# A change to a kernel

A Trainium2 kernel in raw Bass. Each change is traced through the code before it is run; then its result is given, and at the end why.

## The inputs

From the reference program:

~~~python
D_MODEL = 1024
BATCH = 1
SEQ = 256
DEPTH = 1
DEC_BATCH = 8
DEC_SEQ = 1
PAST_LEN = 256
PAGE_SIZE = 128
H_A = 4
DK_A = 128
DV_A = 128
W_A = H_A * DV_A
HGRN_CHUNK = 64
H_B = 4
DK_B = 64
DV_B = 2 * DK_B
QK_B = H_B * 2 * DK_B
W_B = H_B * DV_B
Q_BLOCK = 128
NEG_INF = -1e30
N_EXPERTS = 32
TOP_K = 4
D_FF = D_MODEL
SWIGLU_LIMIT = 7.0
SWIGLU_ALPHA = 1.702
MOE_BLOCK = 128
EPS = 1e-6
IN_SPLITS = (W_A, 2 * W_A, 3 * W_A, 4 * W_A, 4 * W_A + QK_B, 4 * W_A + 2 * QK_B,
             4 * W_A + 2 * QK_B + W_B, 4 * W_A + 2 * QK_B + W_B + D_MODEL)
D_IN = 4 * W_A + 2 * QK_B + W_B + 2 * D_MODEL
kernel_name = 'hgrn2_diffattn_moe_decoder_step'
~~~

The reference program's inputs, by name, type and shape:

~~~text
x_prompt: float32 [1, 256, 1024]
x_sample: float32 [8, 1, 1024]
cache_k: float32 [1, 20, 128, 4, 128]
cache_v: float32 [1, 20, 128, 4, 128]
state_hgrn: float32 [1, 8, 4, 128, 128]
page_table: int32 [8, 2]
c_prompt: float32 [1, 1024]
c_sample: float32 [8, 1024]
w_mod: float32 [1, 1024, 6144]
b_mod: float32 [1, 6144]
g_pre_mix: float32 [1, 1024]
g_post_mix: float32 [1, 1024]
g_pre_ffn: float32 [1, 1024]
g_post_ffn: float32 [1, 1024]
w_in: float32 [1, 1024, 5632]
hgrn_lb: float32 [2, 512]
g_hgrn: float32 [1, 4, 128]
lam_q1: float32 [1, 64]
lam_k1: float32 [1, 64]
lam_q2: float32 [1, 64]
lam_k2: float32 [1, 64]
g_subln: float32 [1, 128]
w_proj_a: float32 [1, 512, 1024]
w_proj_b: float32 [1, 512, 1024]
w_out: float32 [1, 1024, 1024]
w_router: float32 [1, 1024, 32]
b_router: float32 [1, 32]
w_gate_up: float32 [1, 32, 1024, 2048]
b_gate_up: float32 [1, 32, 2048]
w_down: float32 [1, 32, 1024, 1024]
b_down: float32 [1, 32, 1024]
~~~

## The kernel

This version passes the check below. Parts that the changes do not touch are left out, as marked.

~~~python
# ... lines 1 to 3 stand in the diff
import concourse.bass as bass
from concourse import mybir
F32 = mybir.dt.float32
BF16 = mybir.dt.bfloat16
I32 = mybir.dt.int32
U32 = mybir.dt.uint32
ALU = mybir.AluOpType
ACT = mybir.ActivationFunctionType
AX = mybir.AxisListType.X
P = 128
D = 1024
KC = D // P
TP = 256
NS = 8
T = TP + NS
NCH = 3
# ... lines 20 to 27 left out
E = 32
TOPK = 4
M = 32
MAXB = E + T * TOPK // M + 1
LIMIT = 7.0
ALPHA = 1.702
SIG_MAX = 1.0 / (1.0 + math.exp(-ALPHA * LIMIT))
EPS = 1e-6
LAM_INIT = 0.2
# ... lines 37 to 46 stand in the diff
                ("sbias", PAST + 1), ("pair", 32), ("selt", NS), ("maps", 2), ("lamc", 2), ("valid", 2)]
CONST = {}
_at = 0
for _n, _w in CONST_WIDTHS:
    CONST[_n] = (_at, _w)
    _at += _w
NCONST = _at
def constants():
    c = np.zeros((P, NCONST), np.float32)
    def put(name, a):
        at, w = CONST[name]
        c[: a.shape[0], at:at + w] = a
    p = np.arange(P)
    put("ident", np.eye(P))
    put("ones", np.ones((P, P)))
# ... lines 62 to 92 left out
UNITS = [("sc", i) for i in range(4)]
_mods = [("mod", g, k) for g in (1, 2) for k in range(KC)]
MODS_AFTER = 4 * [0] + 4 * [1] + 6 * [2] + 8 * [0]
for _i, _u in enumerate(IN_ORDER):
    for _half in range(2):
        UNITS.append(("in", _u, _half))
        _n = MODS_AFTER[2 * _i + _half]
# ... lines 100 to 103 left out
AUX_ORDER = ["vt"] + [f"xt{k}" for k in range(KC)] + """
# ... lines 105 to 108 left out
AUX_ORDER += "lp sm0 lc sm1 xs rt2 xa0 xa1 l0 rt0 xb0 xb1 l1 rt1".split()
CHUNKS = [2, 0, 1]
AUX = {n: i for i, n in enumerate(AUX_ORDER)}
PROJ_ORDER = [n for u in IN_ORDER for n in IN_NAMES[u]]
PROJ = {n: i for i, n in enumerate(PROJ_ORDER)}
NPROJ = len(PROJ_ORDER)
def build(nc, a, o):
    ctx = ExitStack()
    with ctx:
        def sb(name, shape, dt=F32):
            return ctx.enter_context(nc.sbuf_tensor(name, shape, dt))
        sems = {}
        def S(name):
# ... lines 122 to 128 stand in the diff
        at = 12 * SLOT
        for n, w in (("x", NCH * D), ("gates", 2 * KC * T), ("agT", H * T), ("va", 2 * W), ("vb", 2 * W), ("vas", W),
                     ("vbs", W), ("lamv", 256), ("cT", KC * 32), ("vrows", P), ("VTs", 72), ("VT", P)):
            low[n] = big[:, at:at + w]
            at += w
        assert at <= 9 * UNIT, at
        x = low["x"].rearrange("p (c d) -> p c d", c=NCH)
# ... lines 136 to 141 left out
        lamv = low["lamv"].rearrange("p (i n) -> p i n", i=4)
        cT = low["cT"].rearrange("p (k r) -> p k r", k=KC)
# ... lines 144 to 153 stand in the diff
        tok = sb("tok", [P, W])
        biases = sb("biases", [96, 2 * D], BF16)
        sel = sb("sel", [96, E], BF16)
        zeros = sb("zeros", [96, P], BF16)
        small = sb("small", [P, 672])
        A1 = sb("A1", [P, KC, 9])
        SH1 = sb("SH1", [P, KC, 9])
        A2 = sb("A2", [P, KC, 9])
        SH2 = sb("SH2", [P, KC, 9])
        tab = sb("tab", [1, E + 2], I32)
        used_tab = sb("used_tab", [1, E], I32)
        pgt = sb("pgt", [1, NS * NPG], I32)
# ... lines 166 to 169 left out
        def C(name, rows=P):
            at, w = CONST[name]
# ... lines 172 to 182 left out
        at = base + 4096 + H * T
        KT_ = late[:, at:at + H * T].rearrange("p (h t) -> p h t", h=H)
        ET_rows = late_tile(6, 2 * W).rearrange("p (c n) -> p c n", c=2)
        pa_tile = [late[:, base + 4096:base + 4096 + SLOT].rearrange("p (h n) -> p h n", h=H),
# ... lines 187 to 216 left out
        sh_pieces = late[:, 0:4 * SLOT].rearrange("p (i k n) -> p i k n", i=4, k=2)
# ... lines 218 to 222 left out
        wr = sb("wr", [P, KC, E])
# ... lines 224 to 238 left out
        at = 0
        for n, w in (("ssq", 3), ("rs", 3), ("lb", 12), ("omlb", 4), ("lam", 8), ("egl", 16), ("nm", 16),
                     ("l", 16), ("r", 16), ("snm", 1), ("sl", 1), ("sr", 1), ("top", 24), ("idx", 24),
                     ("idf", 24), ("ge", 12), ("gs", 3), ("gr", 3), ("g", 12), ("grel", 12),
                     ("nb", 32), ("incl", 32), ("cmp", 32), ("first", NCH), ("y2", 6), ("vaT", 32), ("vbT", 32),
                     ("osa", 32), ("osb", 32), ("gsl", 1), ("coef", 1), ("s2", 6), ("rs2", 3), ("lcon", 2 * E)):
            sm[n] = (at, w)
            at += w
        assert at <= 672, at
        def sv(n, lo=0, hi=None, rows=P, r0=0):
            s, w = sm[n]
            return small[r0:rows, s + lo:s + (w if hi is None else hi)]
        mo = {}
# ... lines 252 to 266 stand in the diff
        mask = cst[:, dead + 896:dead + 992].rearrange("p (c e) -> p c e", c=NCH)
        lg = cst[:, dead + 992:dead + 1088].rearrange("p (c e) -> p c e", c=NCH)
        picked = cst[:, dead + 1088:dead + 1472].rearrange("p (c k e) -> p c k e", c=NCH, k=TOPK)
        place = mo["Pm"].rearrange("p (c e) -> p c e", c=NCH)
        mo["eqG"] = cst[:, dead + 1088:dead + 1472]
        mo["Pg"] = cst[:, dead + 512:dead + 608]
        x1_last = modf[:, 0:D]
        squares = cst[:, dead:dead + 512]
        ffn_scale = [(0, 768, attf), (768, D, C("sbias")[:, 0:256])]
# ... lines 276 to 282 stand in the diff
            return tile[32 * j + 32 - NS:32 * j + 32, :].rearrange("t (u w) -> t u w", u=4)
        def own_cols_of(rows, j):
            return rows.rearrange("t (u g w) -> t g u w", u=4, g=4)[:, j]
        def x1_of(c):
            return x1_last if c == 1 else G[:, 1, :]
# ... lines 288 to 305 stand in the diff
            return PB[5 + (AUX[name] + 1) % 3]
        rows_of = [P, P, NS]
        def after_unit(n):
            u = UNITS[n]
            if u[0] == "mod":
# ... lines 311 to 313 left out
            if u[0] == "in" and u[1] == FIRST:
                return "aux_full", AUX["r4"] + 1
# ... lines 316 to 324 left out
        @block.sync
# ... lines 326 to 343 stand in the diff
                             (vrows[VC + 8:VC + 72, :], a["c_sample"].rearrange("a (k p) -> (a k) p", p=P)),
                             (cst[:, 0:P + E], a["consts"][:, 0:P + E])):
                sp.dma_start(dst, src).then_inc(S("small_loaded"), 16)
            sp.dma_start(x[:, 0:2, :], a["x_prompt"][0].rearrange("(c p) d -> p c d", p=P)).then_inc(S("x_loaded"), 16)
            for n, u in enumerate(UNITS):
                if n >= 4:
                    sem, value = after_unit(n - 4)
                    sp.wait_ge(S(sem), value)
# ... lines 352 to 354 left out
                if u[0] == "mod":
                    src = wmod[:, u[2], u[1] * 2048:(u[1] + 1) * 2048]
                elif u[0] == "sc":
                    src = wmod[:, 2 * u[1]:2 * u[1] + 2, D:2 * D]
                    dst = dst.rearrange("p (k n) -> p k n", k=2)
                elif u[0] == "in":
                    src = win[:, :, u[1] * 512 + u[2] * 256:u[1] * 512 + (u[2] + 1) * 256]
                    dst = dst.rearrange("p (k n) -> p k n", k=KC)
                elif u[0] == "pb":
# ... lines 364 to 368 left out
                    dst = dst.rearrange("p (k n) -> p k n", k=2)
# ... lines 370 to 376 stand in the diff
                    load_unit(0)
                    sp.wait_ge(S("out_stored"), 32)
                    sp.wait_ge(S("oa_gated"), 1)
                    load_unit(8)
            sp.wait_ge(S("merge_full"), 2 * KC)
            sp.wait_ge(S("st_stored"), 16)
            for h in range(2):
                sp.wait_ge(S(f"s0_{h}_stored"), 32)
            for n in range(1, 4):
                load_unit(n)
            sp.wait_ge(S("merge_free"), 2 * KC)
            load_unit(7)
            load_unit(6)
            sp.wait_ge(S("wo_half_used"), 1)
            load_unit(4)
            sp.wait_ge(S("yo_full"), 5)
            load_unit(5)
            sp.wait_ge(S("x_spilled"), 16 * 5)
            sp.wait_ge(S("h2_ready"), 2)
# ... lines 396 to 416 stand in the diff
                cols = slice(j * 256, (j + 1) * 256)
                sp.dma_start(x1r[32 * j:32 * j + NS, 2, 0:256], x_spill[TP:T, cols]).then_inc(S("x1_back"), 16)
                sp.dma_start(g2r[32 * j:32 * j + NS, 1, 0:256], g_rows[1, 1:9, cols]).then_inc(S("g2_loaded"), 16)
            for j in range(2):
                sp.wait_ge(S("final_ready"), 3)
                sp.dma_start(o[1][:, 0, j * 256:(j + 1) * 256], outr[32 * j:32 * j + NS, 2, 0:256]
                             ).then_inc(S("samples_stored"), 16)
            sp.wait_ge(S("samples_stored"), 64)
        @block.gpsimd
        def _(pool):
            pool.dma_start(pgt[0:1, :], a["page_table"].rearrange("(a b) n -> a (b n)", a=1)).then_inc(S("pg_loaded"), 16)
            pool.dma_start(mod[0:4, 0, :].rearrange("j (s n) -> j s n", s=2),
# ... lines 429 to 435 stand in the diff
                pool.dma_start(mod[32 * j:32 * j + 9, 1:3, :], src).then_inc(S("bmod_loaded"), 16)
            for i, n in enumerate(("lam_q1", "lam_k1", "lam_q2", "lam_k2")):
                pool.dma_start(lamv[:, i, :], bass.AP(a[n].tensor, 0, [[0, P], [1, 64]])).then_inc(S("lam_loaded"), 16)
            pool.dma_start(bias_f[:, 0:2 * D], a["b_gate_up"][0]).then_inc(S("bias_loaded"), 16)
            for j in range(4):
                g = a["g_post_mix"] if j < 2 else a["g_post_ffn"]
                src = bass.AP(g.tensor, (j % 2) * 512, [[0, 32], [1, 512]])
                pool.dma_start(gpost[32 * j:32 * j + 32, :], src).then_inc(S("gpost_loaded"), 16)
            for j in range(2):
                src = bass.AP(a["g_pre_ffn"].tensor, j * 512, [[0, 32], [1, 512]])
                pool.dma_start(gpre[32 * j:32 * j + 32, :], src).then_inc(S("gpost_loaded"), 16)
            pool.dma_start(wr[:, :, :], a["w_router"][0].rearrange("(k p) e -> p k e", p=P)).then_inc(S("wr_loaded"), 16)
# ... lines 448 to 451 left out
            def pages(b, dst, cache, sem):
                for g in range(NPG):
                    page = pool.value_load(pgt[0:1, b * NPG + g:b * NPG + g + 1], min_val=0,
                                           max_val=a["cache_k"].shape[1] - 1)
# ... lines 456 to 488 left out
            for which, (g, first) in enumerate(((1, 0), (2, 2), (1, 2), (2, 0))):
                for i in range(2):
                    j = first + i
                    pool.dma_start(g_rows[which, :, i * 512:(i + 1) * 512],
                                   mod[32 * j:32 * j + 9, g, :]).then_inc(S("rows_stored"), 16)
# ... lines 494 to 499 left out
            pool.memset(wide[:, 2 * D:3 * D], 0.0).then_inc(S("zeroed"), 1)
# ... lines 501 to 517 left out
            for j in range(4):
                pool.dma_start(own_cols_of(x_spill[TP:T, :], j), own_rows(sx1, j)).then_inc(S("x_spilled"), 16)
            pool.wait_ge(S("x1_half"), 2)
            pool.dma_start(x_spill[0:P, :], x1_of(0)).then_inc(S("x_spilled"), 16)
            pool.wait_ge(S("x1_half"), 4)
            pool.dma_start(x_spill[P:TP, :], x1_last).then_inc(S("last_spilled"), 16)
            pool.wait_ge(S("cst_loaded"), 16)
# ... lines 525 to 531 stand in the diff
                                   ).then_inc(S("bdown_loaded"), 16)
        @block.tensor
        def _(pe):
            def begin(name):
                if AUX[name] >= 3:
                    pe.wait_ge(S("aux_free"), AUX[name] - 2)
                return aux(name)
            def full(mm):
                mm.then_inc(S("aux_full"), 1)
            def unit(*key):
                n = UNIT_AT[key]
                pe.wait_ge(S(f"piece{n % 4}_landed"), 16 * (n // 4 + 1))
# ... lines 544 to 553 left out
            def first_bias(bank, kind):
                pe.wait_ge(S("bmod_loaded"), 16)
                for j in range(4):
                    pe.matmul(bank[32 * j:32 * j + 32, 0:256], ident[0:4, j:j + 1].to_broadcast([4, 32]),
                              mod[0:4, 0, kind * 256:(kind + 1) * 256], start=True, stop=False,
# ... lines 559 to 562 left out
            def first_mods(bank, i, kind):
                if i == 0 and kind == 0:
                    first_bias(bank, kind)
# ... lines 566 to 572 stand in the diff
                        mm = pe.matmul(bank[32 * j:32 * j + 32, 0:256], cT[:, 2 * i + k, :], w[:, k, j * 256:(j + 1) * 256],
                                       start=False, stop=(i == 3 and k == 1))
# ... lines 575 to 581 left out
            def first_cols(name, kind):
                pe.wait_ge(S("mod_free" if kind == 0 else "sc_rows"), 1)
                bank = begin(name)
                for q in range(2):
                    mm = tr(bank[:, q * P:(q + 1) * P], mod[:, 0, kind * 256 + q * P:kind * 256 + (q + 1) * P])
# ... lines 587 to 739 left out
            def outer(pair, b):
                banks = [begin(f"ou{2 * pair + i}{b}") for i in range(2)]
                pe.wait_ge(S("aux_free"), AUX["kks"] + 1)
# ... lines 743 to 767 left out
            def out_b(h):
                bank = begin(f"ob{h}")
                pe.wait_ge(S("aux_free"), AUX[f"pt{h}"] + 1)
# ... lines 771 to 819 left out
            def logit_const_parts():
                bank = begin("lp")
                pe.wait_ge(S("wr_loaded"), 32)
                pe.wait_ge(S("aux_free"), AUX["mt1"] + 1)
# ... lines 824 to 868 left out
            def branch(name, src, first):
                for s in range(KC):
                    if first + s == 2:
                        head_sums("a", ETf)
# ... lines 873 to 879 stand in the diff
                        pe.wait_ge(S("merge_free"), i - 3)
# ... lines 881 to 888 left out
            branch("pa", OA, KC)
# ... lines 890 to 912 left out
            def samples_T():
                bank = begin("xs")
                pe.wait_ge(S("h2_ready"), 1)
# ... lines 916 to 918 left out
            def sample_logits():
# ... lines 920 to 922 left out
                for q in range(2):
                    for j in range(4):
                        at = (4 * q + j) * E
# ... lines 926 to 975 left out
            cols = [GU[:, c * E:(c + 1) * E] for c in range(NCH)]
# ... lines 977 to 982 left out
                pe.matmul(cols[c], C("ones", 32), mask[0:32, 2, :], start=True, stop=False, tile_position=(0, 0))
# ... lines 984 to 991 left out
            pe.matmul(sums, C("ones", 32), mask[0:32, 2, :], start=True, stop=False, tile_position=(0, 0))
# ... lines 993 to 995 left out
            pe.matmul(cols[1], C("tri"), mask[:, 1, :], start=False, stop=True).then_inc(S("counts_full"), 1)
            pe.matmul(sums, C("ones"), mask[:, 1, :], start=False, stop=True).then_inc(S("counts_full"), 1)
            def down_biases():
                pe.wait_ge(S("bdown_loaded"), 16 * 8)
                pe.wait_ge(S("gate_T_ready"), 1)
                for c in range(2):
                    for half in range(2):
                        for j in range(4):
                            rows = slice(32 * j, 32 * j + 32)
                            pe.matmul(acc(c, half)[rows, :], gate_T[rows, c * E:(c + 1) * E], b_down[half][rows, :],
                                      start=False, stop=False, tile_position=(32 * j, 32 * j))
                for j in range(4):
                    rows = slice(32 * j, 32 * j + 32)
# ... lines 1009 to 1011 left out
            def groups(row):
                return row.rearrange("p (t u h j c) -> p t j h u c", t=2, u=2, h=2, j=2)
            def gather():
# ... lines 1015 to 1019 left out
                for j in range(4):
                    rows = slice(32 * j, 32 * j + 32)
# ... lines 1022 to 1025 left out
            def scatter_prompt(last, chunks=(0, 1)):
                for c in chunks:
                    for half in range(2):
                        rows = slice(64 * half + 32 * c, 64 * half + 32 * c + 32)
# ... lines 1030 to 1032 left out
            def scatter_samples(last):
                for j in range(4):
                    rows = slice(32 * j, 32 * j + 32)
                    mm = pe.matmul(ACC2[32 * j:32 * j + NS, 0:256], mo["PgT"][rows, TP:T],
                                   mo["y"][rows, (j % 2) * 256:(j % 2 + 1) * 256], start=False, stop=last,
                                   tile_position=(32 * j, 32 * j))
                mm.then_inc(S("scattered"), 1)
            def gates_T():
                for c in range(2):
                    for j in range(4):
                        pe.matmul(GU[32 * j:32 * j + 32, c * P:(c + 1) * P], mo["Pg"][:, c * M:(c + 1) * M],
                                  ident, start=True, stop=True, tile_position=(0, 32 * j))
                for j in range(4):
                    mm = pe.matmul(GU[32 * j:32 * j + 32, TP:T], mo["Pg"][0:32, 2 * M:3 * M], C("selt", 32),
                                   start=True, stop=True, tile_position=(0, 32 * j))
                mm.then_inc(S("gates_turned"), 1)
            def gate_up(e, b):
                    pe.wait_ge(S("xT_ready"), b + 1)
                    pe.wait_ge(S("pgT_ready"), b + 1)
# ... lines 1052 to 1065 stand in the diff
                    pe.wait_ge(S("y_ready"), b + 1)
                    gather()
                    scatter_prompt(False)
                    scatter_samples(False)
                    pe.wait_ge(S("pg_ready"), b + 1)
                    pe.wait_ge(S("gu_free"), b + 1)
# ... lines 1072 to 1092 stand in the diff
            pe.wait_ge(S("h2_ready"), NCH)
            gather()
            pe.wait_ge(S("aux_free"), AUX["rt1"] + 1)
# ... lines 1096 to 1119 left out
            for j in range(4):
                rows = slice(64 * (j // 2), 64 * (j // 2) + 64)
# ... lines 1122 to 1125 left out
            for c in range(2):
                for half in range(2):
                    rows = slice(64 * half, 64 * half + 64)
# ... lines 1129 to 1136 left out
        def _(act):
# ... lines 1138 to 1162 left out
            for k in range(KC):
                act.wait_ge(S("aux_full"), AUX[f"xt{k}"] + 1)
                act.wait_ge(S("aux_free"), AUX[f"xt{k}"])
# ... lines 1166 to 1175 left out
            def prompt_exp(h, m):
                i = 2 * h + m
                act.wait_ge(S("s_ready"), i + 1)
                for q, (lo, hi) in enumerate(((0, P), (P, 3 * P))):
# ... lines 1180 to 1182 left out
            def take_rows(name, dst):
                for c in range(2):
                    do(act.activation(dst[:, c, :], bank(f"{name}{c}")[:, :], ACT.Copy), "proj_free")
                if name == "va":
                    act.wait_ge(S("aux_full"), AUX["vbT"] + 1)
                do(act.activation(tok[:, :], bank(f"{name}s")[:, :], ACT.Copy), "proj_free")
# ... lines 1189 to 1195 stand in the diff
            act.wait_ge(S("lam_dots"), 1)
# ... lines 1197 to 1235 left out
            act.wait_ge(S("aux_free"), AUX["ob3"] + 1)
# ... lines 1237 to 1249 left out
            act.wait_ge(S("aux_free"), AUX["na0"])
            for i in range(3):
                act.wait_ge(S("aux_full"), AUX[f"na{i}"] + 1)
# ... lines 1253 to 1260 left out
            def x1_square(c, i):
                act.wait_ge(S("x1_half"), 2 * c + i + 1)
                cols = slice(i * 512, (i + 1) * 512)
                do(act.activation(squares[:, :], x1_of(c)[:, cols], ACT.Square,
                                  accum_out=sv("s2", 2 * c + i, 2 * c + i + 1)), "squares_ready")
            def sum_root(name, c, at):
                act.wait_ge(S("squares_summed"), at)
                do(act.activation(sv(name, c, c + 1), sv(name, c, c + 1), ACT.Sqrt, scale=1.0 / D,
                                  bias=eps[:, :]), "roots_ready")
            def group_root(name, bank):
                act.wait_ge(S("aux_full"), AUX[bank] + 1)
                act.wait_ge(S("aux_free"), AUX[bank])
                do(act.activation(sv(name, 2, 3), aux(bank)[:, 0:1], ACT.Sqrt, scale=1.0 / D, bias=eps[:, :]), "samples_act")
                act.nop().then_inc(S("aux_free"), 1)
            def x1T_copy(c, i, name):
                act.wait_ge(S("aux_full"), AUX[name] + 1)
                act.wait_ge(S("aux_free"), AUX[name])
# ... lines 1278 to 1280 left out
            def parts_copy(c):
                act.wait_ge(S("aux_full"), AUX[f"l{c}"] + 1)
                act.wait_ge(S("aux_free"), AUX[f"l{c}"])
# ... lines 1284 to 1287 left out
            act.wait_ge(S("aux_full"), AUX["lp"] + 1)
            act.wait_ge(S("aux_free"), AUX["lp"])
# ... lines 1290 to 1297 left out
            act.wait_ge(S("aux_full"), AUX["xs"] + 1)
# ... lines 1299 to 1316 left out
            x1T_copy(1, 1, "xb1")
            parts_copy(1)
            act.wait_ge(S("P_ready"), 1)
            do(act.activation(places.rearrange("p c e -> p (c e)"), GU[:, 0:NCH * E], ACT.Copy), "samples_act")
            for step, c in enumerate(CHUNKS):
# ... lines 1322 to 1336 stand in the diff
            act.wait_ge(S("scattered"), nblocks + 1)
            do(act.activation(out_sq[:, 0:256], ACC2[:, 0:256], ACT.Square, accum_out=sv("y2", 4, 5)), "m2_ready")
            for c in range(2):
                act.wait_ge(S("scattered"), nblocks + 2 + c)
                for half in range(2):
                    if half:
                        act.wait_ge(S("gain_read"), 2 * c + 2)
                    do(act.activation(out_sq, acc(c, half), ACT.Square,
                                      accum_out=sv("y2", 2 * c + half, 2 * c + half + 1)), "m2_ready")
            def root(c):
                act.wait_ge(S("m2_summed"), c + 1)
                do(act.activation(sv("rs", c, c + 1), sv("ssq", c, c + 1), ACT.Sqrt, scale=1.0 / D,
# ... lines 1349 to 1367 left out
        def _(dve):
# ... lines 1369 to 1373 left out
            def bank(name):
                dve.wait_ge(S("aux_full"), AUX[name] + 1)
                return aux(name)
            def ts(out, in_, s1, s2, op0, op1=None, sem="dve_link"):
                do(dve.tensor_scalar(out, in_, s1, s2, op0, op1) if op1 is not None
                   else dve.tensor_scalar(out, in_, s1, None, op0), sem)
# ... lines 1380 to 1441 left out
            dve.wait_ge(S("aux_free"), AUX["mt0"])
            free()
            tt(hT[:, :, TP:T], hT[:, :, TP:T], A1[:, :, 1:9], ALU.mult)
            for k in range(KC):
                ts(hT[:, k, 0:TP], hT[:, k, 0:TP], A1[:, k, 0:1], None, ALU.mult, sem="hT_ready")
# ... lines 1447 to 1461 left out
            for k in range(KC):
                ts(hT[:, k, 0:TP], hT[:, k, 0:TP], SH1[:, k, 0:1], None, ALU.add, sem="hT_ready")
# ... lines 1464 to 1478 left out
            for i in range(2):
                cols = slice(i * D, (i + 1) * D)
# ... lines 1481 to 1497 left out
            def biased(h, m):
                i = 2 * h + m
                b = bank(f"sc{h}{m}")
                at, _w = CONST["bias"]
# ... lines 1502 to 1507 left out
            def difference(h):
# ... lines 1509 to 1512 left out
                for q, (lo, hi) in enumerate(((0, P), (P, 3 * P))):
                    r0, r1 = sv("r", 4 * h + q, 4 * h + q + 1), sv("r", 4 * h + 2 + q, 4 * h + 3 + q)
# ... lines 1515 to 1640 left out
            def head_sum(branch, msf):
                for i in range(3):
                    cols = slice(i * 352, (i + 1) * 352)
# ... lines 1644 to 1710 left out
            def y_gain(c, i):
                dve.wait_ge(S("squares_ready"), 4 * c + i + 1)
                dve.wait_ge(S("g1_loaded"), 48)
                cols = slice(i * 512, (i + 1) * 512)
# ... lines 1715 to 1719 left out
            def residual(c):
                dve.wait_ge(S("roots_ready"), 2 * c + 1)
                do(dve.reciprocal(sv("rs", c, c + 1), sv("rs", c, c + 1)))
                for i in range(2):
                    cols = slice(i * 512, (i + 1) * 512)
# ... lines 1725 to 1737 left out
            def h2_rows(c):
                for lo, hi, row in ffn_shift:
                    stt(xn[:, c, lo:hi], xn[:, c, lo:hi], sv("rs2", c, c + 1), row, ALU.mult, ALU.add)
                dve.nop().then_inc(S("h2_ready"), 1)
            def read_logits(c):
                stt(lg[:, c, :], bank(f"rt{c}")[:, 0:E], sv("rs2", c, c + 1), sv("lcon", 0, E), ALU.mult, ALU.add)
                dve.wait_ge(S("aux_free"), AUX[f"rt{c}"])
# ... lines 1745 to 1756 left out
            def top_less(c):
                ts(sv("gr", c, c + 1), sv("top", 8 * c, 8 * c + 1), -1.0, None, ALU.mult, sem="top_ready")
# ... lines 1759 to 1767 left out
            dve.wait_ge(S("aux_free"), AUX["lc"])
# ... lines 1769 to 1808 left out
            pos = GU[:, 0:NCH * E].rearrange("p (c e) -> p c e", c=NCH)
# ... lines 1810 to 1812 left out
            do(dve.scalar_tensor_tensor(P3, C("iota_slot").unsqueeze(1).to_broadcast([P, NCH, M]), 1.0,
                                        sv("first").unsqueeze(2).to_broadcast([P, NCH, M]), ALU.add, ALU.is_equal), "P_ready")
            over = mo["eq"][:, 0:9 * E].rearrange("p (e s) -> p e s", e=E)
            dve.wait_ge(S("counts_full"), 2)
            tt(over, DN[:, 0:E].unsqueeze(2).to_broadcast([P, E, 9]),
               C("steps").unsqueeze(1).to_broadcast([P, E, 9]), ALU.is_gt)
            do(dve.tensor_reduce(sv("nb"), over, AX, ALU.add))
            do(dve.tensor_tensor_scan(sv("incl"), C("ones")[:, 0:E], sv("nb"), 0.0, ALU.mult, ALU.add))
            do(dve.memset(tab[0:1, :], 0))
            dve.wait_ge(S("gathered"), 1)
# ... lines 1823 to 1829 stand in the diff
            do(dve.memset(mo["y"], 0.0), "y_ready")
            dve.nop().then_inc(S("gates_turned"), 1)
            tt(sv("cmp"), sv("incl"), sv("nb"), ALU.subtract)
            dve.wait_ge(S("samples_act"), 7)
            stt(place, sv("cmp").unsqueeze(1).to_broadcast([P, NCH, E]), float(M), places, ALU.mult, ALU.add)
            tt(picked, onehot, place.unsqueeze(2).to_broadcast([P, NCH, TOPK, E]), ALU.mult)
            do(dve.tensor_reduce(sv("grel"), picked.rearrange("p c k e -> p (c k) e"), AX, ALU.add))
            ts(sv("grel", 2 * TOPK, 3 * TOPK), sv("grel", 2 * TOPK, 3 * TOPK), C("valid")[:, 1:2], None, ALU.add)
            do(dve.tensor_tensor(eq3, iota, g3, ALU.is_equal))
            for step, c in enumerate(CHUNKS):
                dve.wait_ge(S("ge_ready"), step + 1)
                do(dve.reciprocal(sv("gs", c, c + 1), sv("gs", c, c + 1)))
                ts(sv("ge", 4 * c, 4 * c + 4), sv("ge", 4 * c, 4 * c + 4), sv("gs", c, c + 1), None, ALU.mult)
                pick = picked[:, c, :, :]
                tt(pick, onehot[:, c, :, :], sv("ge", 4 * c, 4 * c + 4).unsqueeze(2).to_broadcast([P, TOPK, E]), ALU.mult)
# ... lines 1845 to 1851 stand in the diff
                dve.tensor_tensor(eqG3, eq3, ge3, ALU.mult).then_inc(S("eqG_ready"), 1)
                dve.tensor_scalar(sv("grel"), sv("grel"), float(-M), None, ALU.add).then_inc(S("grel_moved"), 1)
# ... lines 1854 to 1857 left out
                dve.wait_ge(S("gathered"), b + 1)
# ... lines 1859 to 1880 stand in the diff
                expert_block(b)
                dve.wait_ge(S("y_copied"), b + 1)
                for j in range(4):
                    rows, other = slice(32 * j, 32 * j + 32), slice(32 * (j ^ 1), 32 * (j ^ 1) + 32)
                    mm = dve.tensor_tensor(mo["y"][rows, :], DN[rows, :], mo["y_part"][other, :], ALU.add)
# ... lines 1886 to 1889 left out
            def gained(c, half):
                cols = slice(half * 512, (half + 1) * 512)
                tt(outr[:, c, cols], acc(c, half), g2r[:, 0, cols], ALU.mult, "gain_read")
# ... lines 1893 to 1934 left out
~~~

## The check

Each version is built for the chip and then run in the instruction-level simulator with its race detector on. The run must end, and the outputs must be finite and agree with the reference within bounds. A version can fail by a data race, a semaphore race, a deadlock, NaN or inf, wrong values, a read of memory that it has not written, or a refusal by the build. The simulator fills memory that was never written with NaN and refuses most reads of bytes that still belong to an earlier tile.

## Change 1, to the kernel above

~~~diff
--- before.py
+++ after.py
@@ -1,3 +1,4 @@
+import collections
 import math
 from contextlib import ExitStack
 import numpy as np
@@ -37,10 +38,26 @@
 NEG = -1e30
 SLOT = 2048
 UNIT = 4096
-NSLOT = 10
+HALF = 2048
+NHALF = 21
+NFIRST = 10
 NU = 6
 NLOAD = E * NU
-LAST_ROWS = [(0, 2), (2, 3), (3, 4)]
+def half_place(m):
+    return (m + 1) % NHALF
+def in_halves(n):
+    return n >= NFIRST and (n % NU == 4 or half_place(2 * n + 1) == 0 or n == NLOAD - 1)
+HALF_LANDED = {}
+_count = collections.Counter({"part0_landed": 2, "part1_landed": 2, "part2_landed": 1})
+for _n in range(NLOAD):
+    _count[f"w{_n % NFIRST}_landed"] += 1
+    HALF_LANDED[2 * _n] = (f"w{_n % NFIRST}_landed", 16 * _count[f"w{_n % NFIRST}_landed"])
+    HALF_LANDED[2 * _n + 1] = HALF_LANDED[2 * _n]
+    if in_halves(_n) and _n < NLOAD - 1:
+        _name = f"part{_count['halves'] % 3}_landed"
+        _count["halves"] += 1
+        _count[_name] += 1
+        HALF_LANDED[2 * _n + 1] = (_name, 16 * _count[_name])
 D_IN = 5632
 CONST_WIDTHS = [("ident", 128), ("onehot_e", E), ("ones", 128), ("tri", 128), ("iota_slot", M), ("iota_e", E),
                 ("steps", 9), ("slot", 1), ("causal", 128), ("bias", H * 384), ("scan", T),
@@ -122,7 +139,11 @@
             if name not in sems:
                 sems[name] = ctx.enter_context(nc.semaphore(name))
             return sems[name]
-        big = sb("big", [P, (NSLOT - 1) * UNIT])
+        halves = sb("halves", [P, NHALF * HALF + KC * T + 2 * D - UNIT])
+        mod = halves[:, 0:1536].rearrange("p (g n) -> p g n", g=3)
+        gpost = halves[:, 1536:HALF]
+        big = halves[:, HALF:HALF + (NFIRST - 1) * UNIT]
+        hTG = halves[:, (NHALF - 2) * HALF:]
         late = big[:, 0:8 * SLOT]
         ring = big[:, 8 * SLOT:12 * SLOT]
         low = {}
@@ -144,10 +165,7 @@
         vrows, VTs, VT = low["vrows"], low["VTs"], low["VT"]
         cst = sb("cst", [P, NCONST])
         wide = sb("wide", [P, NCH * D])
-        hTG = sb("hTG", [P, KC * T + 2 * D])
         hT = hTG[:, 0:KC * T].rearrange("p (k t) -> p k t", k=KC)
-        mod = sb("mod", [P, 3, 512])
-        gpost = sb("gpost", [P, 512])
         gpre = sb("gpre", [P, 512])
         G = hTG[:, KC * T:KC * T + 2 * D].rearrange("p (s n) -> p s n", s=2)
         att_even = sb("att", [P, 2, 384])
@@ -252,15 +270,17 @@
         modf = mod[:, :, :].rearrange("p g n -> p (g n)")
         attf = att_even[:, :, :].rearrange("p m n -> p (m n)")
         dead, _w = CONST["bias"]
-        mo["glu"], mo["lin"], mo["sig"] = (modf[0:64, i * 512:(i + 1) * 512] for i in range(3))
-        act_rows = modf[:, 2 * 512:2 * 512 + 256]
+        at, w = CONST["ones"]
+        mo["lin"] = cst[:, at:at + 256]
+        mo["sig"] = wide[:, 2 * D + 256:2 * D + 512]
         mo["y"] = tok[:, :]
         mo["y_part"] = cst[:, CONST["scan"][0] - 64:CONST["scan"][0] + 448]
         mo["eq"] = attf[:, 0:NCH * TOPK * M]
         mo["Pm"] = attf[:, 384:384 + NCH * M]
         mo["PgT"] = attf[:, 480:480 + T]
-        b_down = [modf[:, 0:512], gpost[:, :]]
-        gate_T = wr[:, :, :].rearrange("p k e -> p (k e)")[:, 0:NCH * E]
+        b_down = [gpre[:, :], wide[:, 2 * D + 512:3 * D]]
+        gate_T, places = (wr[:, :, :].rearrange("p k e -> p (k e)")[:, i * NCH * E:(i + 1) * NCH * E] for i in range(2))
+        places = places.rearrange("p (c e) -> p c e", c=NCH)
         mo["xT"] = cst[:, dead:dead + 256]
         mo["actT"] = cst[:, dead + 256:dead + 512]
         onehot = cst[:, dead + 512:dead + 896].rearrange("p (c k e) -> p c k e", c=NCH, k=TOPK)
@@ -276,7 +296,6 @@
         ffn_shift = [(0, 512, tok[:, :]), (512, D, gpost[:, :])]
         sh2, sx1, sgain, sscale = (wide[:, 2 * D + 256 * i:2 * D + 256 * (i + 1)] for i in range(4))
         lparts = wide[:, 2 * D + 512:2 * D + 768].rearrange("p (c t) -> p c t", c=2)
-        places = wide[:, 2 * D + 768:2 * D + 768 + NCH * E].rearrange("p (c e) -> p c e", c=NCH)
         sshift, h2sT = modf[:, 1024:1280], modf[:, 1280:1536]
         wr_s = gpre[:, 0:KC * E]
         def own_rows(tile, j):
@@ -288,18 +307,19 @@
         x1r = big[:, 3 * UNIT:3 * UNIT + NCH * D].rearrange("p (c d) -> p c d", c=NCH)
         g2r = big[:, 4 * UNIT:4 * UNIT + 2 * D].rearrange("p (s d) -> p s d", s=2)
         outr = big[:, 5 * UNIT:5 * UNIT + NCH * D].rearrange("p (c d) -> p c d", c=NCH)
-        out_sq = big[:, 2 * UNIT:2 * UNIT + 512]
+        out_sq = big[:, 6 * UNIT:6 * UNIT + 512]
         acc_of = {(0, 0): PB[0], (0, 1): PB[1], (1, 0): PB[2], (1, 1): PB[3]}
         GU = PB[4]
         DN, MISC, ACC2 = (PB[5 + ((AUX["rt1"] + 2) + i) % 3] for i in range(3))
         def acc(c, half):
             return acc_of[c, half][:, :]
-        def unit_slot(n):
-            if n % NSLOT == NSLOT - 1:
-                return hTG[:, 0:UNIT]
-            return big[:, (n % NSLOT) * UNIT:(n % NSLOT + 1) * UNIT]
-        def unit_landed(n):
-            return S(f"w{n % NSLOT}_landed"), 16 * (n // NSLOT + 1)
+        def half_tile(m):
+            return halves[:, half_place(m) * HALF:(half_place(m) + 1) * HALF]
+        def unit_tile(n):
+            return halves[:, half_place(2 * n) * HALF:half_place(2 * n) * HALF + UNIT]
+        def half_landed(m):
+            name, value = HALF_LANDED[m]
+            return S(name), value
         def slot(i):
             return ring[:, i * SLOT:(i + 1) * SLOT]
         def aux(name):
@@ -326,18 +346,21 @@
         def _(sp):
             wmod = a["w_mod"][0].rearrange("(k p) n -> p k n", p=P)
             win = a["w_in"][0].rearrange("(k p) n -> p k n", p=P)
-            def load_unit(n):
+            def unit_of(n):
                 e, u = n // NU, n % NU
                 if u < 4:
-                    src = a["w_gate_up"][0, e, u * 2 * P:(u + 1) * 2 * P, :].rearrange("(p r) n -> p (r n)", r=2)
-                else:
-                    src = a["w_down"][0, e, (u - 4) * 4 * P:(u - 3) * 4 * P, :].rearrange("(p r) n -> p (r n)", r=4)
-                sp.dma_start(unit_slot(n), src).then_inc(unit_landed(n)[0], 16)
+                    return a["w_gate_up"][0, e, u * 2 * P:(u + 1) * 2 * P, :].rearrange("(p r) n -> p (r n)", r=2)
+                return a["w_down"][0, e, (u - 4) * 4 * P:(u - 3) * 4 * P, :].rearrange("(p r) n -> p (r n)", r=4)
+            def load_unit(n):
+                sp.dma_start(unit_tile(n), unit_of(n)).then_inc(half_landed(2 * n)[0], 16)
+            def load_half(m):
+                cols = slice((m % 2) * HALF, (m % 2 + 1) * HALF)
+                sp.dma_start(half_tile(m), unit_of(m // 2)[:, cols]).then_inc(half_landed(m)[0], 16)
             def load_pa():
                 w = a["w_proj_a"][0].rearrange("(h p) n -> p h n", p=P)
                 sp.wait_ge(S("self_ready"), 1)
                 sp.wait_ge(S("pd_ready"), H)
-                sp.dma_start(pa_tile[0], w[:, :, 0:512]).then_inc(S("pa0_landed"), 16)
+                sp.dma_start(pa_tile[0], w[:, :, 0:512]).then_inc(S("part2_landed"), 16)
                 sp.wait_ge(S("ms_ready"), 1)
                 sp.dma_start(pa_tile[1], w[:, :, 512:1024]).then_inc(S("pa1_landed"), 16)
             for dst, src in ((vrows[VC:VC + 8, :], a["c_prompt"].rearrange("a (k p) -> (a k) p", p=P)),
@@ -370,7 +393,7 @@
                 sp.dma_start(dst, src).then_inc(S(f"piece{n % 4}_landed"), 16)
                 if u == ("in", FIRST, 1):
                     for i in range(4):
-                        sp.dma_start(sh_pieces[:, i, :, :], wmod[:, 2 * i:2 * i + 2, 0:D]).then_inc(S(f"sh{i // 2}_landed"), 16)
+                        sp.dma_start(sh_pieces[:, i, :, :], wmod[:, 2 * i:2 * i + 2, 0:D]).then_inc(S(f"part{i // 2}_landed"), 16)
                 if u == ("wo", 1):
                     sp.wait_ge(S("s0_ready"), H)
                     sp.wait_ge(S("oF_ready"), 1)
@@ -396,21 +419,30 @@
             sp.wait_ge(S("x1_half"), 4)
             sp.wait_ge(S("aux_full"), AUX["l1"] + 1)
             load_unit(9)
+            sp.wait_ge(S("last_spilled"), 16)
+            sp.wait_ge(S("h2_ready"), NCH)
+            load_half(2 * NFIRST)
             sp.wait_ge(S("tab_ready"), 1)
-            for n in range(NSLOT, NLOAD):
-                e, u = (n - NSLOT) // NU, (n - NSLOT) % NU
-                if n == NSLOT or u == 0:
-                    before = sp.value_load(used_tab[0:1, e:e + 1], min_val=0, max_val=NU * MAXB)
-                sp.wait_ge(S("w_used"), before + (u + 1))
-                if n < NLOAD - 1:
-                    load_unit(n)
-                else:
-                    src = a["w_down"][0, E - 1, 4 * P:8 * P, :].rearrange("(p r) n -> p (r n)", r=4)
-                    for i, (r0, r1) in enumerate(LAST_ROWS):
-                        cols = slice(r0 * D, r1 * D)
-                        sp.dma_start(unit_slot(n)[:, cols], src[:, cols]).then_inc(S(f"piece{i}_landed"), 16)
-            before = sp.value_load(used_tab[0:1, E - 2:E - 1], min_val=0, max_val=NU * MAXB)
-            sp.wait_ge(S("w_used"), before + NU)
+            user = -1
+            for n in range(NFIRST, NLOAD):
+                for m in range(2 * n, 2 * n + 2):
+                    if m < NHALF or (m % 2 == 0 and not in_halves(n)):
+                        continue
+                    e, h = (m - NHALF) // (2 * NU), (m - NHALF) % (2 * NU)
+                    if e != user:
+                        user = e
+                        before = sp.value_load(used_tab[0:1, e:e + 1], min_val=0, max_val=2 * NU * MAXB)
+                    sp.wait_ge(S("w_used"), before + (h + 1))
+                    if not in_halves(n):
+                        load_unit(n)
+                    elif m < 2 * NLOAD - 1:
+                        load_half(m)
+                    else:
+                        for i in range(2):
+                            sp.dma_start(half_tile(m)[:, i * D:(i + 1) * D], unit_of(n)[:, (2 + i) * D:(3 + i) * D]
+                                         ).then_inc(S(f"piece{i}_landed"), 16)
+            before = sp.value_load(used_tab[0:1, E - 2:E - 1], min_val=0, max_val=2 * NU * MAXB)
+            sp.wait_ge(S("w_used"), before + 2 * NU)
             sp.dma_start(x1r[:, 0:2, :], x_spill[0:TP, :].rearrange("(c p) d -> p c d", p=P)).then_inc(S("x1_back"), 16)
             sp.dma_start(g2r[:, 0, :], bass.AP(g_rows.tensor, 9 * D, [[0, P], [1, D]])).then_inc(S("g2_loaded"), 16)
             for j in range(4):
@@ -429,7 +461,7 @@
                            bass.AP(a["b_mod"].tensor, 0, [[256, 4], [D, 2], [1, 256]])).then_inc(S("bmod_loaded"), 16)
             pool.memset(mod[:, 1:3, :], 0.0).then_inc(S("zeroed"), 1)
             pool.wait_ge(S("hT_ready"), KC)
-            pool.wait_ge(S("sh1_landed"), 32)
+            pool.wait_ge(S("part1_landed"), 32)
             pool.wait_ge(S("zeroed"), 1)
             for j in range(4):
                 src = bass.AP(a["b_mod"].tensor, 2048 + j * 512, [[0, 9], [2048, 2], [1, 512]])
@@ -525,7 +557,6 @@
             pool.tensor_copy(sel[:, :], C("onehot_e", 96)).then_inc(S("sel_ready"), 1)
             pool.wait_ge(S("h2_ready"), NCH)
             pool.wait_ge(S("aux_full"), AUX["xb1"] + 1)
-            pool.wait_ge(S("last_spilled"), 16)
             for j in range(4):
                 for half in range(2):
                     pool.dma_start(b_down[half][32 * j:32 * j + 32, :], a["b_down"][0, :, half * 512:(half + 1) * 512]
@@ -566,7 +597,7 @@
                 if kind:
                     w = unit("sc", i).rearrange("p (k n) -> p k n", k=2)
                 else:
-                    pe.wait_ge(S(f"sh{i // 2}_landed"), 32)
+                    pe.wait_ge(S(f"part{i // 2}_landed"), 32)
                     w = sh_pieces[:, i, :, :]
                 for k in range(2):
                     for j in range(4):
@@ -873,7 +904,7 @@
                     if name == "pb":
                         w = unit(name, s // 4).rearrange("p (h n) -> p h n", h=H)
                     else:
-                        pe.wait_ge(S(f"pa{s // 4}_landed"), 16)
+                        pe.wait_ge(S("part2_landed" if s < 4 else "pa1_landed"), 16)
                         w = pa_tile[s // 4]
                     i = first + s
                     if i >= 4:
@@ -1052,14 +1083,12 @@
                     for j in range(4):
                         pe.matmul(GU[32 * j:32 * j + 32, :], sel[:, e:e + 1].to_broadcast([96, M]), groups(biases[:, :])[:, j // 2, j % 2],
                                   start=True, stop=False)
-                    for u in range(4):
-                        pe.wait_ge(*unit_landed(e * NU + u))
-                        w = unit_slot(e * NU + u)
-                        for r in range(2):
-                            for j in range(4):
-                                mm = pe.matmul(GU[32 * j:32 * j + 32, :], mo["xT"][:, (2 * u + r) * M:(2 * u + r + 1) * M],
-                                               groups(w[:, r * 2 * D:(r + 1) * 2 * D])[:, j // 2, j % 2],
-                                               start=False, stop=(u == 3 and r == 1))
+                    for k in range(8):
+                        m = 2 * NU * e + k
+                        pe.wait_ge(*half_landed(m))
+                        for j in range(4):
+                            mm = pe.matmul(GU[32 * j:32 * j + 32, :], mo["xT"][:, k * M:(k + 1) * M],
+                                           groups(half_tile(m))[:, j // 2, j % 2], start=False, stop=(k == 7))
                         mm.then_inc(S("w_used"), 1)
             def rest(e, b):
                     pe.wait_ge(S("P_ready"), b + 2)
@@ -1072,21 +1101,19 @@
                     pe.wait_ge(S("sig_ready"), b + 1)
                     gates_T()
                     pe.wait_ge(S("actT_ready"), b + 1)
-                    for u in range(2):
-                        in_pieces = e * NU + 4 + u == NLOAD - 1
+                    for k in range(4):
+                        m = 2 * NU * e + 8 + k
+                        in_pieces = m == 2 * NLOAD - 1
                         if not in_pieces:
-                            pe.wait_ge(*unit_landed(e * NU + 4 + u))
-                        w = unit_slot(e * NU + 4 + u)
-                        for r in range(4):
+                            pe.wait_ge(*half_landed(m))
+                        for r in range(2):
                             if in_pieces:
-                                for i, (r0, _r1) in enumerate(LAST_ROWS):
-                                    if r == r0:
-                                        pe.wait_ge(S(f"piece{i}_landed"), 16 * (len(UNITS[i::4]) + 1))
+                                pe.wait_ge(S(f"piece{r}_landed"), 16 * (len(UNITS[r::4]) + 1))
                             for half in range(2):
-                                j = 2 * half + r % 2
-                                mm = pe.matmul(DN[32 * j:32 * j + 32, :], mo["actT"][:, (4 * u + r) * M:(4 * u + r + 1) * M],
-                                               w[:, r * D + half * 512:r * D + (half + 1) * 512],
-                                               start=(u == 0 and r < 2), stop=(u == 1 and r >= 2))
+                                j = 2 * half + r
+                                mm = pe.matmul(DN[32 * j:32 * j + 32, :], mo["actT"][:, (2 * k + r) * M:(2 * k + r + 1) * M],
+                                               half_tile(m)[:, r * D + half * 512:r * D + (half + 1) * 512],
+                                               start=(k == 0), stop=(k == 3))
                         mm.then_inc(S("w_used"), 1)
             add_zeros(2)
             pe.wait_ge(S("P_ready"), 1)
@@ -1189,7 +1216,7 @@
             for j in range(H):
                 take(QT, "bq", j, scale=0.125)
                 if j == 1:
-                    act.wait_ge(S("sh1_landed"), 32)
+                    act.wait_ge(S("part1_landed"), 32)
                     act.dma_start(cst[:, P + E:], a["consts"][:, P + E:]).then_inc(S("cst_loaded"), 16)
             for j in range(H):
                 take(KT_, "bk", j)
@@ -1322,15 +1349,17 @@
                 act.wait_ge(S("top_ready"), step + 1)
                 do(act.activation(sv("ge", 4 * c, 4 * c + 4), sv("top", 8 * c, 8 * c + 4), ACT.Exp,
                                   bias=sv("gr", c, c + 1), accum_out=sv("gs", c, c + 1)), "ge_ready")
-            act.wait_ge(S("last_spilled"), 16)
             act.wait_ge(S("tab_ready"), 1)
             nblocks = act.value_load(tab[0:1, E:E + 1], min_val=1, max_val=MAXB)
             with act.Fori(0, nblocks) as b:
-                act.wait_ge(S("w_used"), b * NU + 4)
-                act.activation(mo["sig"], GU[0:64, :], ACT.Sigmoid, scale=ALPHA).then_inc(S("sig_ready"), 1)
+                act.wait_ge(S("w_used"), b * 2 * NU + 8)
+                for h in range(2):
+                    sig = act.activation(mo["sig"][64 * h:64 * h + 64, :], GU[0:64, h * 256:(h + 1) * 256], ACT.Sigmoid,
+                                         scale=ALPHA)
+                sig.then_inc(S("sig_ready"), 1)
                 act.wait_ge(S("gates_turned"), b + 2)
                 act.activation(mo["PgT"], GU[:, 0:T], ACT.Copy).then_inc(S("pgT_ready"), 1)
-                act.wait_ge(S("w_used"), b * NU + NU)
+                act.wait_ge(S("w_used"), b * 2 * NU + 2 * NU)
                 act.wait_ge(S("y_ready"), b + 1)
                 act.activation(mo["y_part"], DN[:, :], ACT.Copy).then_inc(S("y_copied"), 1)
             do(act.activation(sv("sl"), eps[:, :], ACT.Sqrt))
@@ -1823,7 +1852,7 @@
             dve.transpose(mo["xT"], MISC[:, 0:256]).then_inc(S("xT_ready"), 1)
             copy(tab[0:1, 1:E + 1], sv("incl", rows=1))
             ts(tab[0:1, E + 1:E + 2], sv("incl", E - 1, E, rows=1), -1.0, None, ALU.add)
-            ts(used_tab[0:1, :], sv("incl", rows=1), -1.0, float(NU), ALU.add, ALU.mult)
+            ts(used_tab[0:1, :], sv("incl", rows=1), -1.0, float(2 * NU), ALU.add, ALU.mult)
             dve.nop().then_inc(S("tab_ready"), 1)
             top_less(0)
             top_less(1)
@@ -1845,7 +1874,6 @@
                 do(dve.tensor_reduce(lg[:, c, :], pick.rearrange("p k e -> p e k"), AX, ALU.add))
             do(dve.transpose(gate_T, lg.rearrange("p c e -> p (c e)")))
             dve.nop().then_inc(S("gate_T_ready"), 1)
-            dve.wait_ge(S("last_spilled"), 16)
             nblocks = dve.value_load(tab[0:1, E:E + 1], min_val=1, max_val=MAXB)
             before_last = dve.value_load(tab[0:1, E + 1:E + 2], min_val=1, max_val=MAXB)
             def expert_block(b):
@@ -1859,22 +1887,24 @@
                 dve.tensor_reduce(P3, eq_sum, AX, ALU.add).then_inc(S("P_ready"), 1)
                 dve.wait_ge(S("gates_turned"), b + 1)
                 dve.tensor_reduce(Pg3, eqG_sum, AX, ALU.add).then_inc(S("pg_ready"), 1)
-                dve.wait_ge(S("w_used"), b * NU + 4)
-                dve.tensor_scalar(mo["lin"], GU[64:128, :], 1.0 + LIMIT, 1.0 - LIMIT, ALU.min, ALU.max
-                                  ).then_inc(S("lin_ready"), 1)
+                dve.wait_ge(S("w_used"), b * 2 * NU + 8)
+                for h in range(2):
+                    lin = dve.tensor_scalar(mo["lin"][64 * h:64 * h + 64, :], GU[64:128, h * 256:(h + 1) * 256],
+                                            1.0 + LIMIT, 1.0 - LIMIT, ALU.min, ALU.max)
+                lin.then_inc(S("lin_ready"), 1)
                 dve.wait_ge(S("lin_ready"), b + 1)
                 dve.wait_ge(S("sig_ready"), b + 1)
-                dve.scalar_tensor_tensor(mo["lin"], GU[0:64, :], LIMIT, mo["lin"], ALU.min, ALU.mult
-                                         ).then_inc(S("gu_free"), 1)
+                for h in range(2):
+                    rows = slice(64 * h, 64 * h + 64)
+                    lin = dve.scalar_tensor_tensor(mo["lin"][rows, :], GU[0:64, h * 256:(h + 1) * 256], LIMIT,
+                                                   mo["lin"][rows, :], ALU.min, ALU.mult)
+                lin.then_inc(S("gu_free"), 1)
                 dve.wait_ge(S("gu_free"), b + 1)
-                for h in range(2):
-                    cols = slice(h * 256, (h + 1) * 256)
-                    mm = dve.scalar_tensor_tensor(act_rows[64 * h:64 * h + 64, :], mo["sig"][:, cols], SIG_MAX,
-                                                  mo["lin"][:, cols], ALU.min, ALU.mult)
-                mm.then_inc(S("act_ready"), 1)
+                dve.scalar_tensor_tensor(mo["lin"], mo["sig"], SIG_MAX, mo["lin"], ALU.min, ALU.mult
+                                         ).then_inc(S("act_ready"), 1)
                 dve.wait_ge(S("act_ready"), b + 1)
                 dve.transpose(mo["actT"].rearrange("p (k m) -> p k m", m=M),
-                              act_rows.rearrange("p (u i r) -> p u r i", u=2, r=4)).then_inc(S("actT_ready"), 1)
+                              mo["lin"].rearrange("p (u i r) -> p u r i", u=2, r=4)).then_inc(S("actT_ready"), 1)
                 dve.wait_ge(S("gathered"), b + 2)
                 dve.transpose(mo["xT"], MISC[:, 0:256]).then_inc(S("xT_ready"), 1)
             with dve.Fori(0, before_last) as b:
~~~

### Trace

1. The diff, hunk by hunk.
- Import: `collections`.
- Constants: `HALF`, `NHALF=21`, `NFIRST=10`, `half_place`, `in_halves`, and `HALF_LANDED`, which uses semaphores `w0..w9_landed` and `part0..2_landed`.
- Buffers: one tensor `halves` holds `mod`, `gpost`, `big` and `hTG`.
- Aliases: `lin` goes to `cst` from "ones", `sig` and `b_down[1]` to `wide`, `b_down[0]` to `gpre`, `places` to `wr`; `glu` and `act_rows` go.
- Tail buffers: `out_sq` moves to `6 * UNIT`.
- SP: loads by unit or half, `part*` names, new early `load_half(20)`, new refill loop.
- Pool, ACT, DVE: `last_spilled` waits removed, `part1_landed` renamed.
- PE: `w_used` rises per half, 12 per block.
- ACT and DVE: thresholds `b*12+8` and `b*12+12`; sigmoid and `lin` computed in two partition halves; `used_tab` scaled by 12.

2. Space. Old: big 36864 + hTG 4160 + mod 1536 + gpost 512 = 43072 floats. New: 21·2048 + 2112 + 2048 − 4096 = 43072. The total is unchanged. `big` covers 2048..38912 and `hTG` starts at 19·2048 = 38912, so the views abut.

3. Tile addresses. Unit 0 has place 1, which is `big` offset 0. Unit 9 has places 19 and 20, which is hTG 0:4096. Half 20 has place 0, which is `mod`+`gpost`; half 21 has place 1. Can a full unit straddle the wrap? Only with `half_place(2n+1) == 0`, and `in_halves` takes all of those.

4. Refill. For m the earlier occupant is m−21. At m=21: e=0, h=0, wait `w_used >= before+1`, and half 0 is used. Unit 11 skips m=22 and waits at m=23 for half 2, which covers half 1. Last: m=383 replaces 362, e=30, h=2. `used_tab = (incl−1)*12` counts 8+4 increments per block. Data reuse of the tiles is closed.

5. End of the ring. Expert 31 has m=372..383, places 16..20, 0..6. In `big` that is halves 15..17 and 0..5. `x1r` (unit 3), `g2r` (4), `outr` (5) and `out_sq` (6) lie in halves 6..13. The final wait `before + 2 * NU` covers expert 30. Clear.

6. Matmul arithmetic. In `gate_up`, k=2u+r and 2048 columns per half match the old slices. In `rest`, actT index 2k+r equals 4u+r, with j and start/stop unchanged. The last half waits on piece 0 and piece 1, with one DMA on each; half 382 uses `w1_landed`. Consistent.

7. `load_half(2 * NFIRST)` overwrites `mod`/`gpost`. `x1_last` is spilled (`last_spilled`), and its PE reads and `h2sT` precede bank l1, which SP awaits by `aux_full`. `gpost` and `sshift` feed h2 rows, awaited by `h2_ready` NCH. The removed waits guarded writes into `modf`, which those engines no longer make there.

8. New aliases. `lin` is `cst` 160:416, exactly ones and tri; `iota_slot` starts at 416. The counts matmuls and the scan precede `w_used` 8. The printed loop uses neither; lines 1096 to 1119 are left out. `sig` covers `sx1`, whose four spill DMAs sit under `x_spilled` 80, awaited by SP before it loads unit 9, which PE must see before ACT writes `sig`. Operands: `GU[0:64]` in PSUM with `lin[64:128]` is one SBUF and one PSUM input, so no pair of SBUF quadrants differs.

9. WAR on `sig` and `lin`. The next ACT write needs `w_used` 12(b+1)+8, and PE passed `actT_ready` b+1 before that, which DVE signals after `act_ready`. Ordered.

10. `b_down[1] = wide[:, 2D+512:3D]` covers `lparts` (2D+512:2D+768). `parts_copy(1)` writes it after `x1T_copy(1, 1, "xb1")`, for l1 and then rt1. The pool DMA waits only for `aux_full` of xb1 and `h2_ready` 3. Does `h2_ready` 3 follow rt1? That depends on whether `h2_rows(1)` stands after `read_logits(1)`, in left-out lines. A data race stays possible, undecided here.

11. Landed semaphores. `HALF_LANDED[0]` is (`w0_landed`, 16). `HALF_LANDED[20]` is (`w0_landed`, 32), and `HALF_LANDED[21]` is (`part0_landed`, 48). SP issues `load_unit(0)` without waiting for it to land, later `load_half(20)`. Which line makes unit 0's sixteen increments arrive first? Candidates are `last_spilled`, `h2_ready`, `x_spilled`, `merge_free` and `yo_full`. PE first waits for `w0_landed` in `gate_up`, after `P_ready` and the block setup. In the old code unit 10 waited for `w_used` 1, so PE had passed its wait on 16 first.

12. Does the shared SP queue settle it? The Trainium skill's DMA page says completion is not FIFO per issuing engine: each engine posts its own +1, and two DMAs in flight on one semaphore let a wait pass on mixed increments. So a wait on one of these semaphores can be met by some increments of each of two loads in flight on it.

13. Is it only the start? Middle trip: unit 22 has 22%6=4, so `load_half(44)` on `w2_landed` waits for half 23. PE's wait for unit 12 (half 24, `w2_landed` 32) comes after half 23's use, so it is unordered. Generally an even half 2n needs 2n−21 used, while its semaphore's previous wait is for half 2n−20. Whole units wait one half further and are safe; odd halves use `part*`, whose turn comes round much later. The piece and spill semaphores in this code keep such waits apart: `x_spilled` is awaited at its full 80, with `last_spilled` separate.

14. `part*` reuse. `part0` and `part1` are awaited at 32, and `part2` at 16 by PE, long before their first ring increment behind `w_used`. These are fine.

15. Weighing. Tiles, counts and arithmetic hold. The fault on the printed lines is in the `w` semaphores: for unit 22, `load_half(44)` can increment `w2_landed` before PE's wait for unit 12's half 24 and with no order to unit 12's increments. It is structural on every schedule. The `lparts` overlap is only possible. A semaphore race is the forecast; some chance remains that the detector accepts the two loads from one queue.

Verdict before the run: it fails with a semaphore race (chance of passing: 27 in 100).

### Result

The version failed with a data race.

~~~text
RaceCondition: Single-core race (core 0)
WRITE(wide) without proper synchronization with prior op READ(wide) which is PE instruction #1003, but this WRITE is only synchronized with PE instructions through #989. The current op is SDMA packets on SWDGE queue 0 (qPoolDynamic) engines 0,1,2,3,4,5,6,7,8,9,10,11,12,13,14,15 (#111 on engine 0).
Prior Instruction I-3341 :  PE Matmult wait:S[x1T1_copied]>=3 out=[dt.float32@PB5_set:[[512, 128], [1, 32]]] in=[dt.float32@cst_set+128:[[2721, 128], [1, 32]], dt.float32@wide_set+2688:[[3072, 128], [1, 128]]] start_tensor_calc=True stop_tensor_calc=True tile_size=(128, 128) tile_position=(0, 0)  update:S[aux_full]++1
Current Instruction I-1951 :  PL DMACopy out=[dt.float32@wide_set+2560:[[3072, 32], [1, 512]]] in=[dt.float32@in_b_down_set+512:[[1024, 32], [1, 512]]] queue=qPoolDynamic mode=Copy oob_is_err=True cce_op=AluOpType.bypass single_packet=False ant_dge_precooked=False  update:S[bdown_loaded]+=16
~~~

## Trying a fix

Step 10 found this overlap: the Pool write at `wide` 2560 is `b_down[1]`; PE #1003, the `lparts` read at 2688, lies past the #989 it is synchronized with. Waiting for `rt1` covers it. Steps 11 to 13's semaphore fault and `sig` over `sx1` are mended too.

~~~diff
--- before.py
+++ after.py
@@ -355,4 +355,6 @@
                 sp.dma_start(unit_tile(n), unit_of(n)).then_inc(half_landed(2 * n)[0], 16)
             def load_half(m):
+                name, value = HALF_LANDED[m]
+                sp.wait_ge(S(name), value - 16)
                 cols = slice((m % 2) * HALF, (m % 2 + 1) * HALF)
                 sp.dma_start(half_tile(m), unit_of(m // 2)[:, cols]).then_inc(half_landed(m)[0], 16)
@@ -557,5 +559,5 @@
             pool.tensor_copy(sel[:, :], C("onehot_e", 96)).then_inc(S("sel_ready"), 1)
             pool.wait_ge(S("h2_ready"), NCH)
-            pool.wait_ge(S("aux_full"), AUX["xb1"] + 1)
+            pool.wait_ge(S("aux_full"), AUX["rt1"] + 1)
             for j in range(4):
                 for half in range(2):
@@ -1350,4 +1352,5 @@
                 do(act.activation(sv("ge", 4 * c, 4 * c + 4), sv("top", 8 * c, 8 * c + 4), ACT.Exp,
                                   bias=sv("gr", c, c + 1), accum_out=sv("gs", c, c + 1)), "ge_ready")
+            act.wait_ge(S("x_spilled"), 16 * 5)
             act.wait_ge(S("tab_ready"), 1)
             nblocks = act.value_load(tab[0:1, E:E + 1], min_val=1, max_val=MAXB)
~~~

`rt1` is the last bank in `AUX_ORDER`, so its count covers both `lparts` reads. Each half load now follows the earlier increments of its semaphore, all from DMAs that SP issued before, so no deadlock is expected. Unit 9 belongs to expert 1, so step 8's chain misses block 0's `sig`; the ACT wait on 80 closes that. Left-out readers of `ones`, `gpre` or `wr` remain the main risk, and passing is likely. Chance of passing: 77 in 100.

The patched version passed the check.

The pass confirms that the reported race is gone; nothing was run on a chip. It tests the three hunks only together. That `rt1` is the last reader rests on left-out lines. No run shows that the waits in `load_half` and on `x_spilled` are needed. For odd halves on the `part*` semaphores, `value - 16` is more order than step 14 calls for. No printed part of the change is given up, and the race is cured.

## Why change 1 failed

The deciding rule, from the message, is that a write must be ordered, by a wait or otherwise, after every earlier read of its bytes. Before the change, `b_down` lay on `modf[:, 0:512]` and `gpost`, so these DMAs never touched `lparts`.

A chip could be harmed: the Trainium skill's architecture page calls unsynchronised access to the same memory a real hazard. Bias bytes landing after the copy into `lparts` and before that read would corrupt the chunk 1 logits.

The trace in hindsight. Step 10 had the pair but left it "undecided here", and step 15 ranked it "only possible". It did not weigh that a separate `xb1` wait beside `h2_ready` 3 suggests the latter does not cover the later `rt1`. PE, too, waits for `h2_ready` and separately for `aux_free` at `AUX["rt1"] + 1`.

Step 8's chain is false for the first `sig` write. Block 0 writes `sig` at `w_used` 8, after units 0 to 3, so PE need not have seen unit 9. Some order may come another way: on one ring a later bias write follows an earlier spill read, and PE awaits `bdown_loaded`. Where `down_biases` is called is not printed, so a second race is possible, and no run showed one.

Step 13 holds against the code. A DMA increment that a wait did not count is safe only if it is ordered after that wait or after the increments it counted, and `load_half(44)` had neither order on `w2_landed`. The first run stopped elsewhere, so this fault was not shown. In the patched version SP first awaits the semaphore's earlier value, which gives the second order.

To carry over. When a write moves onto a reused buffer, find the readers of the buffer's former contents and check that the write is ordered after each of them; where a counter gives that order, check that the awaited value reaches the last reader it counts. When a scratch write moves onto a buffer that a DMA still reads, check the order from the very first write on.
